# A change to a kernel

A Trainium2 kernel in raw Bass for eight cores. Each change is traced through the code before it is run; then its result is given, and at the end why.

## The inputs

From the reference program:

~~~python
D_MODEL = 1024
BATCH = 16
SEQ = 2048
DEPTH = 1
HEAD_DIM = 64
DIFF_HEADS = 4
DIFF_VDIM = 2 * HEAD_DIM
DIL_HEADS = 8
DIL_CONFIGS = ((128, 1), (512, 4), (2048, 16))
DIFF_WIDTH = DIFF_HEADS * DIFF_VDIM
DIL_WIDTH = DIL_HEADS * HEAD_DIM
MIX_WIDTH = DIFF_WIDTH + DIL_WIDTH
DIFF_QK_COLS = DIFF_HEADS * 2 * HEAD_DIM
IN_COLS = 2 * DIFF_QK_COLS + DIFF_WIDTH + 3 * DIL_WIDTH
D_FF = 2816
ROPE_THETA = 500000.0
ROPE_DIM = HEAD_DIM // 4
BLOCK = 128
EPS = 1e-5
def setup_inputs(seed: int = 0) -> dict:
    key = jax.random.key(seed)
    ks = jax.random.split(key, 20)
    f32 = jnp.float32
    def nrm(k, shape, scale):
        return jax.random.normal(k, shape, f32) * scale
    def gain(k, shape):
        return 1.0 + 0.02 * jax.random.normal(k, shape, f32)
    return {
        "x": jax.random.normal(ks[0], (BATCH, SEQ, D_MODEL), f32),
        "positions": jnp.broadcast_to(jnp.arange(SEQ, dtype=jnp.int32), (BATCH, SEQ)),
        "ffn1_norm": gain(ks[1], (DEPTH, D_MODEL)),
        "ffn1_gate": nrm(ks[2], (DEPTH, D_MODEL, D_FF), D_MODEL ** -0.5),
        "ffn1_up": nrm(ks[3], (DEPTH, D_MODEL, D_FF), D_MODEL ** -0.5),
        "ffn1_down": nrm(ks[4], (DEPTH, D_FF, D_MODEL), D_FF ** -0.5),
        "mix_norm": gain(ks[5], (DEPTH, D_MODEL)),
        "w_in": nrm(ks[6], (DEPTH, D_MODEL, IN_COLS), D_MODEL ** -0.5),
        "lambda_q1": nrm(ks[7], (DEPTH, HEAD_DIM), 0.1),
        "lambda_k1": nrm(ks[8], (DEPTH, HEAD_DIM), 0.1),
        "lambda_q2": nrm(ks[9], (DEPTH, HEAD_DIM), 0.1),
        "lambda_k2": nrm(ks[10], (DEPTH, HEAD_DIM), 0.1),
        "subln_gain": gain(ks[11], (DEPTH, DIFF_VDIM)),
        "w_out": nrm(ks[12], (DEPTH, MIX_WIDTH, D_MODEL), MIX_WIDTH ** -0.5),
        "ffn2_norm": gain(ks[13], (DEPTH, D_MODEL)),
        "ffn2_gate": nrm(ks[14], (DEPTH, D_MODEL, D_FF), D_MODEL ** -0.5),
        "ffn2_up": nrm(ks[15], (DEPTH, D_MODEL, D_FF), D_MODEL ** -0.5),
        "ffn2_down": nrm(ks[16], (DEPTH, D_FF, D_MODEL), D_FF ** -0.5),
        "final_norm": gain(ks[17], (D_MODEL,)),
    }
~~~

## The kernel

This version passes the check below. Parts that the changes do not touch are left out, as marked.

~~~python
import math
from contextlib import ExitStack
import numpy as np
import ml_dtypes
import concourse.bass as bass
import concourse.mybir as mybir
from concourse.bass_utils import run_bass_kernel_spmd
F32 = mybir.dt.float32
BF16 = mybir.dt.bfloat16
I32 = mybir.dt.int32
ALU = mybir.AluOpType
AF = mybir.ActivationFunctionType
AX = mybir.AxisListType
NCORES = 8
NSEQ = 2
D = 1024
S = 2048
DFF = 2816
NCH = DFF // 128
NT = S // 128
EPS = 1e-5
GROUPS = [range(0, 4), range(4, 8), range(8, 12), range(12, 16), range(16, 22)]
NG = len(GROUPS)
GROUP_OF = [g for g, grp in enumerate(GROUPS) for _ in grp]
NHEAD = 3
FFN_ORDER = [(c, tq) for tq in range(4) for c in range(NHEAD)] + [(c, tq) for c in range(NHEAD, NCH) for tq in range(4)]
FFN_POS = {ct: i for i, ct in enumerate(FFN_ORDER)}
NIT = len(FFN_ORDER)
LAMBDA_INIT = 0.8 - 0.6 * math.exp(-0.3 * 0)
PI = math.pi
PIC = 3.1415925
def ring_round(f, c, n):
    return f * len(range(c % n, NCH, n)) + c // n + 1
def ring_before(f, c, n):
    if c >= n:
        return f, c - n
    if f == 0:
        return None
    return f - 1, range(c % n, NCH, n)[-1]
NU = 8
PRE = 20
class Step:
    def __init__(self, u, kind, qt, m):
        self.u, self.kind, self.qt, self.m = u, kind, qt, m
        if kind == "A":
            self.jj = max(0, m - 4 * qt)
            self.width = 512 - 128 * self.jj
            self.masked = m >= 4 * qt
        else:
            self.blocks = dil_blocks(kind, qt)
            self.width = 128 * len(self.blocks)
            self.masked = True
        self.last = kind == "A" and m == 4 * qt + 3
def dil_blocks(kind, qt):
    if kind == "d1":
        return [(512 * qt + 128 * j, 512 * qt + 128 * j, 1, 4 * qt + j, j) for j in range(4)]
    if kind == "b1":
        return [(512 * qt + 128 * (j - 1), 512 * qt + 128 * j, 1, 4 * qt + j - 1, j) for j in range(4) if 4 * qt + j > 0]
    if kind == "d4":
        return [(512 * qt + r, 512 * qt + r, 4, 4 * qt + r, r) for r in range(4)]
    if kind == "b4":
        return [(512 * (qt - 1) + r, 512 * qt + r, 4, 4 * (qt - 1) + r, r) for r in range(4)]
    return [(4 * qt + r, 4 * qt + r, 16, 4 * qt + r, 4 * qt + r) for r in range(4)]
STEPS = []
# ... lines 65 to 75 left out
NS = len(STEPS)
LAG = 3
def running(flags):
    out = [0]
    for f in flags:
        out.append(out[-1] + int(f))
    return out
MASKS = running(st.masked for st in STEPS)
VALUES = running(st.kind != "d16" for st in STEPS)
TILE_OF = running(st.last for st in STEPS)
# ... lines 86 to 98 left out
FILL = fill_plan()
TURN = [None] * NS
USE_ITEM, USE_TURN, USES = {}, {}, []
# ... lines 102 to 118 left out
NUSE = len(USES)
ITEMS = running(w == "p" for w in USES)
TURNS = running(w == "t" for w in USES)
ROPE_AT = {UNIT0[0] + 20: 1}
for _u in range(1, NU - 1):
    ROPE_AT[UNIT0[_u] + (32 if _u < 4 else 13)] = _u + 1
def build_nc():
    nc = bass.Bass("TRN2", target_bir_lowering=False)
    es = ExitStack()
    def din(name, shape, dt=F32):
        return nc.dram_tensor(name, list(shape), dt, kind="ExternalInput").ap()
    x_in = din("x", [NSEQ, S, D])
    pos_in = din("positions", [NSEQ, S], I32)
    g_ffn1 = din("ffn1_norm", [1, D])
    w1g = din("ffn1_gate", [NCH, 128, D])
# ... lines 134 to 151 left out
    y_out = nc.dram_tensor("y", [NSEQ, S, D], F32, kind="ExternalOutput").ap()
    gains = (g_ffn1, g_mix, g_ffn2, g_fin)
    ffn_w = ((w1g, w1u, w1d), (w2g, w2u, w2d))
    def sb(name, shape, dt):
        return es.enter_context(nc.sbuf_tensor(name, list(shape), dt))
    x_sb = sb("x_sb", [128, NT, D], F32)
    hT = sb("hT", [128, 8, S], BF16)
    hb = sb("hb", [128, 2, D], BF16)
    junk = sb("junk", [128, D], BF16)
    ss = sb("ss", [128, 2, NT], F32)
    rstd = sb("rstd", [128, 2, NT], F32)
    ident = sb("ident", [128, 128], BF16)
    maskb = sb("maskb", [128, 256], BF16)
    onesb = sb("onesb", [128, 64], BF16)
    invf = sb("invf", [128, 2], F32)
    epsc = sb("epsc", [128, 1], F32)
    lamt = sb("lamt", [128, 4, 64], F32)
    lams = sb("lams", [128, 4], F32)
    neglam = sb("neglam", [128, 1], F32)
    gcol = sb("gcol", [128, 1], F32)
# ... lines 172 to 187 left out
    PT = U16[:, 0:4096].rearrange("p (s h t) -> p s h t", s=4, h=2)
# ... lines 189 to 194 left out
    QK = U16[:, 33824:42016].rearrange("p (s t) -> p s t", s=4)
    CS = U16[:, 42016:44064].rearrange("p (s t) -> p s t", s=2)
    RR = U16[:, 44064:46112].rearrange("p (s t) -> p s t", s=2)
    win = U16[:, 46112:52256].rearrange("p (s c f) -> p s c f", s=6, c=8)
    wout = [U16[:, 33824:37920].rearrange("p (s f) -> p s f", s=4), U16[:, 46112:50208].rearrange("p (s f) -> p s f", s=4)]
    gain_b = U16[:, 50208:52256].bitcast(F32)
    xst = U16[:, 46112:52256].bitcast(F32).rearrange("p (s f) -> p s f", s=3)
    vx = x_sb[:, 12:16, :].rearrange("p (s a) b -> p s (a b)", s=2).bitcast(BF16).rearrange("p s (d b c) -> p s d b c", d=2, b=16)
    V4, V16 = vx[:, :, 0], vx[:, :, 1]
    tmpj = junk[:].bitcast(F32).rearrange("p (j c) -> p j c", j=4)
    rt = hb[:].rearrange("p a b -> p (a b)").bitcast(F32).rearrange("p (a b) -> p a b", a=2)
    x_dram = nc.dram_tensor("x_spill", [4, 128, D], F32, kind="Internal").ap()
    v_dram = nc.dram_tensor("v_turn", [2, S, 128], BF16, kind="Internal").ap()
    pall = es.enter_context(nc.psum_tensor("pall", [128, 8, 512], F32))
    pb = [pall[:, i, :] for i in range(8)]
    pt = [[pb[i].bitcast(BF16) for i in two] for two in ((0, 1), (2, 3), (2, 3))]
    pt7 = pb[7].bitcast(BF16)
    pflat = pall[:].rearrange("p a b -> p (a b)")
    def sem(name):
        return es.enter_context(nc.semaphore(name))
    d_ident, d_xt = sem("d_ident"), [sem(f"d_xt{i}") for i in range(3)]
    d_const, d_lam, d_gain, d_wout = sem("d_const"), sem("d_lam"), sem("d_gain"), sem("d_wout")
    d_x = [sem(f"d_x{t}") for t in range(NT)]
    d_wg = [sem(f"d_wg{i}") for i in range(4)]
    d_wu = [sem(f"d_wu{i}") for i in range(4)]
    d_wd = [sem(f"d_wd{i}") for i in range(6)]
    d_pos = sem("d_pos")
    d_win = [sem(f"d_win{i}") for i in range(6)]
    d_out = [sem(f"d_out{i}") for i in range(4)]
    d_gain_f = sem("d_gain_f")
# ... lines 225 to 230 left out
    pe_u, pe_s, pe_av, pe_o = sem("pe_u"), sem("pe_s"), sem("pe_av"), sem("pe_o")
    act_sq, act_lg, act_rt, act_hT, act_silu = sem("act_sq"), sem("act_lg"), sem("act_rt"), sem("act_hT"), sem("act_silu")
    act_fsq, act_flg, act_frt = sem("act_fsq"), sem("act_flg"), sem("act_frt")
    act_lam, act_sin, act_e = sem("act_lam"), sem("act_sin"), sem("act_e")
    act_l4, act_r4, act_y, act_r = sem("act_l4"), sem("act_r4"), sem("act_y"), sem("act_r")
    act_pj = sem("act_pj")
    dve_init, dve_hb, dve_hT = sem("dve_init"), sem("dve_hb"), sem("dve_hT")
    dve_aT, dve_y, dve_rt, dve_o, dve_os = sem("dve_aT"), sem("dve_y"), sem("dve_rt"), sem("dve_o"), sem("dve_os")
    dve_one, dve_tt, dve_ro, dve_m = sem("dve_one"), sem("dve_tt"), sem("dve_ro"), sem("dve_m")
    dve_rd, dve_t, dve_q, dve_ss, dve_x = sem("dve_rd"), sem("dve_t"), sem("dve_q"), sem("dve_ss"), sem("dve_x")
    pool_an = sem("pool_an")
    def use_count(s, n):
        return s * NUSE + n + 1
    def item_made(s, u, k):
        return use_count(s, USE_ITEM[12 * u + k])
    def item_done(s, u, k):
        return s * ITEMS[NUSE] + ITEMS[USE_ITEM[12 * u + k] + 1]
    def wait_taken(e, s, n):
        if USES[n] == "p":
            e.wait_ge(act_pj, s * ITEMS[NUSE] + ITEMS[n + 1])
        else:
            e.wait_ge(dve_tt, s * TURNS[NUSE] + TURNS[n + 1])
    def values_done(s, i):
        return s * VALUES[NS] + VALUES[i + 1]
    def of_parity(s, u):
        return s * 4 + u // 2 + 1
    def dil_of_parity(s, u):
        return s * 2 + (u - 4) // 2 + 1
    GATHERS, SCATTERS = 20, 4
    block = es.enter_context(nc.Block())
    def sp_gain(e, tn):
        if tn > 0:
            e.wait_ge(dve_hb, 16 * tn)
        e.dma_start(out=gain_b if tn % 3 == 2 else gain_a, in_=gains[tn % 3].partition_broadcast(128)).then_inc(d_gain, 16)
    def sp_x(e, s, t):
        if s > 0:
            e.wait_ge(dve_os, 16 * (s - 1) + t + 1)
        e.dma_start(out=x_sb[:, t, :], in_=x_in[s, t * 128:(t + 1) * 128, :]).then_inc(d_x[t], 16)
    def sp_gather(e, s, u, qk):
        par = u % 2
        for hf in range(2):
            ts = slice(hf * 1024, (hf + 1) * 1024)
            r0 = 64 * hf + 32 * qk
            e.dma_start(out=RR[r0:r0 + 32, 0, :], in_=QK[48:80, 2 * par + qk, ts]).then_inc(d_ga[par], 16)
            for k in range(4):
                p0 = 48 + 8 * (k ^ 1)
                e.dma_start(out=RR[r0 + 8 * k:r0 + 8 * k + 8, 1, :],
                            in_=QK[p0:p0 + 8, 2 * par + qk, ts]).then_inc(d_ga[par], 16)
# ... lines 279 to 298 left out
                e.wait_ge(dve_hb, 16 * (3 * s + 2))
            if u >= 6:
                e.wait_ge(pe_av, values_done(s, UNIT0[u - 1] - 1))
            e.dma_start(out=V4[:, par].rearrange("p (m r) c -> p m (r c)", m=4),
                        in_=v_dram[par].rearrange("(m i r) c -> i m (r c)", m=4, r=4)).then_inc(d_vl[par], 16)
            e.dma_start(out=V16[:, par].rearrange("p b c -> p (b c)"),
                        in_=v_dram[par].rearrange("(i r) c -> i (r c)", r=16)).then_inc(d_vl[par], 16)
    @block.sync
    def _(e):
        sp_x(e, 0, 0)
        e.dma_start(out=ident[:], in_=c_ident).then_inc(d_ident, 16)
        sp_gain(e, 0)
        for t in range(1, 4):
            sp_x(e, 0, t)
        for a, b in ((maskb, c_mask), (invf, c_invf)):
            e.dma_start(out=a[:], in_=b).then_inc(d_const, 16)
        for i, lap in enumerate((lq1, lk1, lq2, lk2)):
            e.dma_start(out=lamt[:, i, :], in_=lap.partition_broadcast(128)).then_inc(d_lam, 16)
        e.dma_start(out=gcol[:], in_=subln.rearrange("o e -> e o")).then_inc(d_lam, 16)
        e.wait_ge(d_wu[NHEAD - 1], 16)
        for t in range(4, NT):
            sp_x(e, 0, t)
        for s in range(NSEQ):
            if s > 0:
                for k in range(4):
                    e.wait_ge(d_out[k], 16 * 4 * s)
            for hf in range(2):
                e.dma_start(out=posi[64 * hf:64 * hf + 64, :],
                            in_=pos_in[s, hf * 1024:(hf + 1) * 1024].partition_broadcast(64)).then_inc(d_pos, 16)
            sp_gain(e, 3 * s + 1)
            for b in range(12, 16):
                e.wait_ge(dve_y, ((2 * s + 1) * NG - 1) * 32 + 2 * b + 2)
                e.dma_start(out=x_dram[b - 12], in_=x_sb[:, b, :]).then_inc(d_xs, 16)
            for u in range(NU):
                sp_unit(e, s, u)
            e.wait_ge(pe_u, item_made(s, NU - 1, 11))
            sp_gain(e, 3 * s + 2)
            e.wait_ge(dve_ro, 6 * NU * (s + 1))
            e.dma_start(out=gain_f, in_=g_fin.partition_broadcast(128)).then_inc(d_gain_f, 16)
            for b in range(12, 16):
                e.wait_ge(pe_av, values_done(s, UNIT0[7 if b < 14 else 8] - 1))
                e.dma_start(out=x_sb[:, b, :], in_=x_dram[b - 12]).then_inc(d_xr[b - 12], 16)
            if s + 1 < NSEQ:
                sp_gain(e, 3 * s + 3)
                for t in range(NT):
                    if t >= 3:
                        e.wait_ge(dve_hb, 16 * (3 * s + 3) + t - 2)
                    e.dma_start(out=xst[:, t % 3, :], in_=x_in[s + 1, t * 128:(t + 1) * 128, :]).then_inc(d_xt[t % 3], 16)
            for t in range(NT):
                e.wait_ge(dve_os, 16 * s + t + 1)
                e.dma_start(out=y_out[s, t * 128:(t + 1) * 128, :], in_=ostage[:, t % 4, :]).then_inc(d_out[t % 4], 16)
                if s + 1 < NSEQ:
                    sp_x(e, s + 1, t)
        for k in range(4):
            e.wait_ge(d_out[k], 16 * 4 * NSEQ)
    def pool_gate_up(e, f, c):
        held = ring_before(f, c, 4)
        if held:
            e.wait_ge(pe_gate, held[0] * NIT + FFN_POS[held[1], 3] + 1)
        e.dma_start(out=wg_r[c % 4], in_=ffn_w[f % 2][0][c]).then_inc(d_wg[c % 4], 16)
        if held:
            e.wait_ge(pe_up, held[0] * NIT + FFN_POS[held[1], 3] + 1)
        e.dma_start(out=wu_r[c % 4], in_=ffn_w[f % 2][1][c]).then_inc(d_wu[c % 4], 16)
    def pool_down(e, f, c):
        held = ring_before(f, c, 6)
        if held:
            e.wait_ge(pe_down, (held[0] * NG + GROUP_OF[held[1]] + 1) * 32)
        e.dma_start(out=wd_r[:, c % 6], in_=ffn_w[f % 2][2][c * 128:(c + 1) * 128, :]).then_inc(d_wd[c % 6], 16)
    def pool_ffn_head(e, f):
        if f % 2:
            e.wait_ge(pe_av, VALUES[NS] * (f // 2 + 1))
        for c in range(NHEAD if f == 0 else NHEAD + 1):
            pool_gate_up(e, f, c)
    def pool_ffn_body(e, f):
        if f == 0:
            e.wait_ge(d_x[7], 16)
            pool_gate_up(e, f, NHEAD)
        for c in range(NHEAD):
            pool_down(e, f, c)
        for c in range(NHEAD, NCH):
            if c > NHEAD:
                pool_gate_up(e, f, c)
            pool_down(e, f, c)
    def pool_win(e, s, u):
        cols = (u, 4 + u, 8 + u) if u < 4 else (8 + u, 12 + u, 16 + u)
        for k, col in enumerate(cols):
            n = 3 * u + k
            if u >= 2:
                e.wait_ge(pe_u, item_made(s, u - 2, 4 * k + 3))
            e.dma_start(out=win[:, n % 6].rearrange("p c f -> p (c f)"), in_=w_in[col]).then_inc(d_win[n % 6], 16)
    def pool_scale(e, s, t):
        tg, k = 16 * s + t, t % 2
        e.wait_ge(act_r4, tg + 1)
        if t >= 2:
            e.wait_ge(pe_u, use_count(s, USE_TURN[t - 2]))
        e.tensor_tensor(out=an[:, k], in0=am[:, k], in1=rs4[:, k, :].unsqueeze(2).to_broadcast([128, 4, 128]),
                        op=ALU.mult).then_inc(pool_an, 1)
# ... lines 396 to 409 left out
    def _(e):
        pool_ffn_head(e, 0)
        for s in range(NSEQ):
            pool_ffn_body(e, 2 * s)
            pool_win(e, s, 0)
            pool_win(e, s, 1)
            pool_mixer(e, s)
            pool_ffn_head(e, 2 * s + 1)
            pool_ffn_body(e, 2 * s + 1)
            if s + 1 < NSEQ:
                pool_ffn_head(e, 2 * s + 2)
    def pe_turn(e, tn, t):
        k, i = t % 2, tn * 16 + t
        e.wait_ge(dve_hb, i + 1)
        if i == 0:
            e.wait_ge(d_ident, 16)
        if t >= 2:
            pe_hT_block(e, tn, t - 2)
        else:
            if tn % 3 == 2:
                e.wait_ge(act_e, NS * (tn // 3 + 1))
            elif tn % 3 == 1:
                e.wait_ge(dve_aT, (2 * (tn // 3) + 1) * NIT)
            elif tn > 0:
                e.wait_ge(act_silu, 2 * (tn // 3) * NIT)
        for dc in range(8):
            ins = e.transpose(pt[tn % 3][k][:, dc * 128:(dc + 1) * 128], hb[:, k, dc * 128:(dc + 1) * 128], ident[:])
        ins.then_inc(pe_tr, 1)
    def pe_hT_block(e, tn, t):
        if tn == 0:
            e.wait_ge(dve_hT, t + 1)
        else:
            e.wait_ge(act_hT, (tn - 1) * 16 + t + 1)
    def pe_gate_up(e, f, c, tq):
        it = f * NIT + FFN_POS[c, tq]
        k = it % 2
        ts = slice(tq * 512, (tq + 1) * 512)
        e.wait_ge(d_wg[c % 4], 16 * ring_round(f, c, 4))
        if it >= 2:
            e.wait_ge(act_silu, it - 1)
        for dc in range(8):
            ins = e.matmul(pb[k], lhsT=wg_r[c % 4][:, dc * 128:(dc + 1) * 128], rhs=hT[:, dc, ts], start=dc == 0, stop=dc == 7)
        ins.then_inc(pe_gate, 1)
        e.wait_ge(d_wu[c % 4], 16 * ring_round(f, c, 4))
        if it >= 2:
            e.wait_ge(dve_aT, it - 1)
        for dc in range(8):
            ins = e.matmul(pb[2 + k], lhsT=wu_r[c % 4][:, dc * 128:(dc + 1) * 128], rhs=hT[:, dc, ts], start=dc == 0, stop=dc == 7)
        ins.then_inc(pe_up, 1)
    def pe_y_block(e, f, g, b):
        grp = GROUPS[g]
        if b == 0:
            for cc in grp:
                e.wait_ge(d_wd[cc % 6], 16 * ring_round(f, cc, 6))
        if b % 4 == 0:
            e.wait_ge(dve_aT, f * NIT + max(FFN_POS[cc, b // 4] for cc in grp) + 1)
        for dh in range(2):
            yi = (f * NG + g) * 32 + b * 2 + dh
            if yi >= 4:
                e.wait_ge(dve_y, yi - 3)
            for cc in grp:
                ins = e.matmul(pb[4 + yi % 4], lhsT=aT[:, cc % 8, b * 128:(b + 1) * 128],
                               rhs=wd_r[:, cc % 6, dh * 512:(dh + 1) * 512], start=cc == grp[0], stop=cc == grp[-1])
            ins.then_inc(pe_down, 1)
    def pe_ffn_head(e, f, tn, turned):
        for tq in range(4):
            for t in range(max(turned, 4 * tq), 4 * tq + 4):
                if t == 4 * tq and tq > 0:
                    e.wait_ge(act_silu, f * NIT + FFN_POS[NHEAD - 1, tq - 1] + 1)
                pe_turn(e, tn, t)
            pe_hT_block(e, tn, 4 * tq + 3)
            if turned == NT and tq == 0:
                pe_hT_block(e, tn, NT - 1)
                if f % 2 == 1:
                    e.wait_ge(dve_o, 32 * (f // 2 + 1))
            for c in range(NHEAD):
                pe_gate_up(e, f, c, tq)
    def pe_ffn_body(e, f):
        for c in range(NHEAD, NCH):
            for tq in range(4):
                pe_gate_up(e, f, c, tq)
            g = GROUP_OF[c]
            if c == GROUPS[g][-1] and g < NG - 1:
                for b in range(NT):
                    pe_y_block(e, f, g, b)
    def pe_item(e, s, item):
# ... lines 496 to 498 left out
        w = (3 * u + kind) % 6
        bank = pb[4 + item % 4] if item < PRE else pb[7]
        if item == 0:
            e.wait_ge(dve_y, (2 * s + 1) * NG * 32)
# ... lines 503 to 508 left out
        if u == 0 and kind == 0:
            pe_hT_block(e, 3 * s + 1, 4 * idx + 3)
        if kind < 2:
            for dc in range(8):
                ins = e.matmul(bank, lhsT=win[:, w, dc, :], rhs=hT[:, dc, idx * 512:(idx + 1) * 512], start=dc == 0, stop=dc == 7)
        else:
            for b in range(4):
                t0 = idx * 512 + b * 128
                for dc in range(8):
                    ins = e.matmul(bank[:, b * 128:(b + 1) * 128], lhsT=hT[:, dc, t0:t0 + 128], rhs=win[:, w, dc, :],
                                   start=dc == 0, stop=dc == 7)
        ins.then_inc(pe_u, 1)
    def pe_turn_tile(e, s, t):
        wait_taken(e, s, USE_TURN[t] - 1)
        e.wait_ge(pool_an, 16 * s + t + 1)
        for j in range(4):
            ins = e.transpose(pt7[:, j * 128:(j + 1) * 128], an[:, t % 2, j, :], ident[:])
        ins.then_inc(pe_u, 1)
    def pe_scores(e, s, i):
        st = STEPS[i]
# ... lines 529 to 536 left out
        if st.kind == "A":
            q0 = st.qt * 512 + 128 * st.jj
            for c in range(2):
                ps = slice(64 * c, 64 * c + 64)
                ins = e.matmul(pb[2 * kp + c][:, 0:st.width], lhsT=Kt[ps, st.m * 128:(st.m + 1) * 128],
                               rhs=Qt[ps, q0:(st.qt + 1) * 512], start=True, stop=True)
        else:
            for n, (k0, q0, d, v, o) in enumerate(st.blocks):
                for h in range(2):
                    ps = slice(64 * h, 64 * h + 64)
                    ins = e.matmul(pb[2 * kp + h][:, 128 * n:128 * n + 128], lhsT=Kt[ps, k0:k0 + 127 * d + 1:d],
                                   rhs=Qt[ps, q0:q0 + 127 * d + 1:d], start=True, stop=True)
        ins.then_inc(pe_s, 1)
    def pe_values_diff(e, s, i):
        st = STEPS[i]
# ... lines 552 to 558 left out
        for j in range(st.jj, 4):
            for c in range(2):
                n = 2 * j + c
                if st.m == 0 and n % 3 == 0:
                    if t == 0:
                        wait_taken(e, s, PRE - 1)
                    else:
                        e.wait_ge(dve_q, 4 * (16 * s + t - 1) + 2 + n // 3)
                ins = e.matmul(pb[4 + n // 3][:, n % 3 * 129:n % 3 * 129 + 129],
                               lhsT=PT[:, slot, c, (j - st.jj) * 128:(j - st.jj + 1) * 128], rhs=V1[:, par, st.m, :],
                               start=st.m == 0 and n % 3 == 0, stop=False, skip_group_check=True)
        ins.then_inc(pe_av, 1)
    def pe_values_dil(e, s, i):
        st = STEPS[i]
        par, slot = st.u % 2, (s * NS + i) % 4
        t = 4 * (st.u - 4) + st.qt
        X, Y = pb[4 + 2 * (t % 2)], pb[5]
# ... lines 576 to 586 left out
        V = V1 if st.kind in ("d1", "b1") else V4
# ... lines 588 to 594 left out
        for h in range(2):
# ... lines 596 to 598 left out
            else:
                out, rhs = Y[hs, :].rearrange("p (i r) -> p r i", r=4), PT[:, slot, h, :].rearrange("p (r i) -> p r i", r=4)
            ins = e.matmul(out, lhsT=onesb[:], rhs=rhs, start=st.kind == "d1", stop=False, skip_group_check=True)
        if st.kind == "d1":
            q = slice(32 * st.qt, 32 * st.qt + 32)
# ... lines 604 to 608 left out
            for h in range(2):
                hs = slice(64 * h, 64 * h + 64)
                ins = e.matmul(Y[hs, :].rearrange("p (i r) -> p r i", r=16), lhsT=onesb[:],
                               rhs=PT16[:, h, :].rearrange("p (r i) -> p r i", r=16)[:, :, q],
                               start=False, stop=False, skip_group_check=True)
        ins.then_inc(pe_av, 1)
    def pe_mixer(e, s):
        for item in range(PRE):
# ... lines 617 to 630 left out
    def pe_out_block(e, s, b):
        if b == 0:
            e.wait_ge(d_wout, 128 * (s + 1))
            e.wait_ge(dve_tt, 16 * (s + 1))
            wait_taken(e, s, NUSE - 1)
            e.wait_ge(dve_x, 16 * (s + 1))
        for dh in range(2):
            yi = s * 32 + b * 2 + dh
            if b >= 2:
                e.wait_ge(dve_o, yi - 3)
            for j in range(8):
                ins = e.matmul(pb[4 + yi % 4], lhsT=mixT[:, j, b * 128:(b + 1) * 128],
                               rhs=wout[j // 4][:, j % 4, dh * 512:(dh + 1) * 512], start=j == 0, stop=j == 7)
            ins.then_inc(pe_o, 1)
    @block.tensor
    def _(e):
        e.wait_ge(dve_init, 1)
        for s in range(NSEQ):
            pe_ffn_head(e, 2 * s, 3 * s, 0 if s == 0 else NT)
            pe_ffn_body(e, 2 * s)
            for b in range(NT + 2):
                if b < NT:
                    pe_y_block(e, 2 * s, NG - 1, b)
                if b >= 2:
                    pe_turn(e, 3 * s + 1, b - 2)
            pe_mixer(e, s)
            for b in range(NT + 2):
                if b < NT:
                    pe_out_block(e, s, b)
                if b >= 2:
                    pe_turn(e, 3 * s + 2, b - 2)
            pe_ffn_head(e, 2 * s + 1, 3 * s + 2, NT)
            pe_ffn_body(e, 2 * s + 1)
            for b in range(NT + 1):
                if b < NT:
                    pe_y_block(e, 2 * s + 1, NG - 1, b)
                if s + 1 < NSEQ and b >= 1:
                    pe_turn(e, 3 * s + 3, b - 1)
    def act_square(e, tn, t):
        seq, w = divmod(tn, 3)
        i = tn * 16 + t
        src = x_sb[:, t, :]
        if w == 0 and seq == 0:
            e.wait_ge(d_x[t], 16)
        elif w == 0:
            src = xst[:, t % 3, :]
            e.wait_ge(d_xt[t % 3], 16 * ((seq - 1) * len(range(t % 3, NT, 3)) + t // 3 + 1))
        elif w == 1:
            e.wait_ge(dve_y, ((2 * seq + 1) * NG - 1) * 32 + 2 * t + 2)
        else:
            e.wait_ge(dve_o, seq * 32 + 2 * t + 2)
        if i >= 1:
            e.wait_ge(act_sq, i)
        if w == 2 and t == 0:
            e.wait_ge(dve_ss, 64 * (seq + 1))
        if tn > 0:
            e.wait_ge(act_lg, (tn - 1) * 16 + t + 1)
        e.activation(out=junk[:], in_=src, func=AF.Square, accum_out=ss[:, 0, t:t + 1]).then_inc(act_sq, 1)
    def act_root(e, tn, t, n):
        i = tn * 16 + t + n
        e.wait_ge(act_sq, i)
        if tn > 0:
            e.wait_ge(dve_hb, (tn - 1) * 16 + t + n)
        r = rstd[:, 0, t:t + n]
        e.activation(out=r, in_=ss[:, 0, t:t + n], func=AF.Ln, bias=epsc[:], scale=1.0 / D).then_inc(act_lg, n)
        e.wait_ge(act_lg, i)
        e.activation(out=r, in_=r, func=AF.Exp, scale=-0.5).then_inc(act_rt, n)
    def act_stat(e, tn, t):
        act_square(e, tn, t)
        act_root(e, tn, t, 1)
    def act_turn(e, tn, t):
        e.wait_ge(pe_tr, tn * 16 + t + 1)
        e.copy(out=hT[:, :, t * 128:(t + 1) * 128], in_=pt[tn % 3][t % 2].rearrange("p (c t) -> p c t", c=8)).then_inc(act_hT, 1)
    def act_final_square(e, s, t):
        i = 16 * s + t
        e.wait_ge(dve_y, (2 * s + 2) * NG * 32 - 32 + 2 * t + 2)
        if i >= 1:
            e.wait_ge(act_fsq, i)
        if t == 0:
            for k in range(2):
                e.wait_ge(d_sc[k], 64 * SCATTERS * (s + 1))
        if s > 0:
            e.wait_ge(act_flg, 16 * (s - 1) + t + 1)
        e.activation(out=junk_f, in_=x_sb[:, t, :], func=AF.Square, accum_out=ss[:, 1, t:t + 1]).then_inc(act_fsq, 1)
    def act_final_root(e, s, t, n):
        i = 16 * s + t + n
        r = rstd[:, 1, t:t + n]
        e.wait_ge(act_fsq, i)
        if s > 0:
            e.wait_ge(dve_os, 16 * (s - 1) + t + n)
        e.activation(out=r, in_=ss[:, 1, t:t + n], func=AF.Ln, bias=epsc[:], scale=1.0 / D).then_inc(act_flg, n)
        e.wait_ge(act_flg, i)
        e.activation(out=r, in_=r, func=AF.Exp, scale=-0.5).then_inc(act_frt, n)
    def act_sin_tile(e, s, ch, j):
        e.wait_ge(dve_rt, 20 * s + 10 * ch + (6 if j == 0 else 10))
        if s > 0 and ch == 0 and j == 0:
            e.wait_ge(dve_os, 16 * s)
            e.wait_ge(act_fsq, 16 * s)
        e.activation(out=CS[:, 1 - j, ch * 512:(ch + 1) * 512], in_=rope_r[:, 0, :], func=AF.Sin,
                     scale=invf[:, 1:2] if j == 0 else 1.0).then_inc(act_sin, 1)
    def act_ffn(e, f):
        for c, tq in FFN_ORDER:
            it = f * NIT + FFN_POS[c, tq]
            k = it % 2
            e.wait_ge(pe_gate, it + 1)
            if it >= 2:
                e.wait_ge(dve_aT, it - 1)
            e.activation(out=sg[:, k, :], in_=pb[k], func=AF.Silu).then_inc(act_silu, 1)
            if f == 0 and c == 0 and tq < 3:
                for t in range(4 * tq + 4, 4 * tq + 8):
                    act_square(e, 0, t)
                act_root(e, 0, 4 * tq + 4, 4)
            if f % 2 == 0 and f > 0 and FFN_POS[c, tq] < 12:
                q, r = divmod(FFN_POS[c, tq], 3)
                if r < 2:
                    act_final_square(e, f // 2 - 1, 4 * q + 2 * r)
                    act_final_square(e, f // 2 - 1, 4 * q + 2 * r + 1)
                else:
                    act_final_root(e, f // 2 - 1, 4 * q, 4)
            if f % 2 == 0 and 6 <= c < 8 and tq == 2:
                act_sin_tile(e, f // 2, c - 6, 0)
            if f % 2 == 0 and 7 <= c < 9 and tq == 0:
                act_sin_tile(e, f // 2, c - 7, 1)
    def act_exp(e, s, i):
        st = STEPS[i]
        g = s * NS + i
# ... lines 757 to 762 left out
        else:
            out = PT[:, g % 4, :, 0:st.width]
            if i >= 4:
                e.wait_ge(pe_av, values_done(s, i - 4))
        e.activation(out=out, in_=pall[:, 2 * kp:2 * kp + 2, 0:st.width], func=AF.Exp, scale=0.125).then_inc(act_e, 1)
    def act_rms(e, s, t):
        tg, k = 16 * s + t, t % 2
        e.wait_ge(dve_ss, 4 * (tg + 1))
        if tg >= 2:
            e.wait_ge(pool_an, tg - 1)
        e.activation(out=rs4[:, k, :], in_=ss4[:, k, :], func=AF.Ln, bias=epsc[:], scale=1.0 / 128).then_inc(act_l4, 1)
        e.wait_ge(act_l4, tg + 1)
        e.activation(out=rs4[:, k, :], in_=rs4[:, k, :], func=AF.Exp, scale=-0.5).then_inc(act_r4, 1)
    def act_den(e, s, i):
        t = 4 * (STEPS[i].u - 4) + STEPS[i].qt
        e.wait_ge(pe_av, values_done(s, i))
        if t >= 2:
            e.wait_ge(dve_x, 16 * s + t - 1)
        else:
            e.wait_ge(pool_an, 16 * (s + 1))
        e.activation(out=rb[:, t % 2, :], in_=pb[5], func=AF.Ln).then_inc(act_y, 1)
    def act_rec(e, s, i):
        t = 4 * (STEPS[i].u - 4) + STEPS[i].qt
        e.wait_ge(act_y, 16 * s + t + 1)
        e.activation(out=rb[:, t % 2, :], in_=rb[:, t % 2, :], func=AF.Exp, scale=-1.0).then_inc(act_r, 1)
    def act_item(e, s, n):
        u, k = divmod(n, 12)
        kind, idx = divmod(k, 4)
        bank = pb[4 + n % 4] if n < PRE else pb[7]
        e.wait_ge(pe_u, item_made(s, u, k))
        if kind < 2:
            e.copy(out=QK[:, 2 * (u % 2) + kind, idx * 512:(idx + 1) * 512], in_=bank).then_inc(act_pj, 1)
        else:
            e.copy(out=V1[:, u % 2, 4 * idx:4 * idx + 4, 0:128], in_=bank.rearrange("p (b c) -> p b c", b=4)).then_inc(act_pj, 1)
    def act_mixer(e, s):
        for item in range(PRE):
# ... lines 799 to 802 left out
                act_den(e, s, i - LAG - 1)
            if i < NS:
                act_exp(e, s, i)
            if ends:
                act_rec(e, s, i - LAG - 1)
            if i < NS and FILL[i] is not None:
                act_item(e, s, FILL[i])
            if i >= 6 and STEPS[i - 6].kind == "A" and STEPS[i - 6].last:
                act_rms(e, s, 4 * STEPS[i - 6].u + STEPS[i - 6].qt)
    @block.scalar
    def _(e):
        e.wait_ge(dve_init, 1)
        for t in range(4):
            act_stat(e, 0, t)
        e.wait_ge(dve_init, 3)
        e.activation(out=lams[:, 2:4], in_=lams[:, 0:2], func=AF.Exp).then_inc(act_lam, 1)
        for s in range(NSEQ):
            act_ffn(e, 2 * s)
            for b in range(NT + 2):
                if b < NT:
                    act_stat(e, 3 * s + 1, b)
                if b >= 2:
                    act_turn(e, 3 * s + 1, b - 2)
            act_mixer(e, s)
            for b in range(NT + 2):
                if b < NT:
                    act_stat(e, 3 * s + 2, b)
                if b >= 2:
                    act_turn(e, 3 * s + 2, b - 2)
            act_ffn(e, 2 * s + 1)
            if s + 1 < NSEQ:
                for b in range(NT + 2):
                    if b < NT:
                        act_stat(e, 3 * s + 3, b)
                    if b >= 2:
                        act_turn(e, 3 * s + 3, b - 2)
            else:
                for b in range(NT):
                    act_final_square(e, s, b)
                    act_final_root(e, s, b, 1)
    def dve_norm_block(e, tn, t):
        k, i = t % 2, tn * 16 + t
        e.wait_ge(act_rt, i + 1)
        if t == 0:
            e.wait_ge(d_gain, 16 * (tn + 1))
        if t >= 2:
            e.wait_ge(pe_tr, i - 1)
        src = xst[:, t % 3, :] if tn % 3 == 0 and tn > 0 else x_sb[:, t, :]
        e.scalar_tensor_tensor(out=hb[:, k, :], in0=src, scalar=rstd[:, 0, t:t + 1],
                               in1=gain_b if tn % 3 == 2 else gain_a,
                               op0=ALU.mult, op1=ALU.mult).then_inc(dve_hb, 1)
    def dve_turn(e, tn, t):
        e.wait_ge(pe_tr, tn * 16 + t + 1)
        e.tensor_copy(out=hT[:, :, t * 128:(t + 1) * 128],
                      in_=pt[tn % 3][t % 2].rearrange("p (c t) -> p c t", c=8)).then_inc(dve_hT, 1)
    def dve_y_block(e, f, g, b):
        for dh in range(2):
            yi = (f * NG + g) * 32 + b * 2 + dh
            xs = x_sb[:, b, dh * 512:(dh + 1) * 512]
            e.wait_ge(pe_down, yi + 1)
            if yi >= 32:
                e.wait_ge(dve_y, yi - 31)
            if f % 2 == 0 and g == 0:
                e.wait_ge(d_x[b], 16 * (f // 2 + 1))
            e.scalar_tensor_tensor(out=xs, in0=pb[4 + yi % 4], scalar=0.5, in1=xs, op0=ALU.mult, op1=ALU.add).then_inc(dve_y, 1)
    def dve_gate(e, f, c, tq):
        it = f * NIT + FFN_POS[c, tq]
        k = it % 2
        e.wait_ge(act_silu, it + 1)
        e.wait_ge(pe_up, it + 1)
        if c >= 8:
            e.wait_ge(pe_down, (f * NG + GROUP_OF[c - 8]) * 32 + 8 * (tq + 1))
        e.tensor_tensor(out=aT[:, c % 8, tq * 512:(tq + 1) * 512], in0=sg[:, k, :], in1=pb[2 + k], op=ALU.mult).then_inc(dve_aT, 1)
    def dve_final(e, s, t):
        e.wait_ge(act_frt, 16 * s + t + 1)
        if t == 0:
            e.wait_ge(d_gain_f, 16 * (s + 1))
        if t >= 4:
            e.wait_ge(d_out[t % 4], 16 * (4 * s + t // 4))
        e.scalar_tensor_tensor(out=ostage[:, t % 4, :], in0=x_sb[:, t, :], scalar=rstd[:, 1, t:t + 1], in1=gain_f,
                               op0=ALU.mult, op1=ALU.mult).then_inc(dve_os, 1)
    def dve_final_part(e, f, it):
        q, r = divmod(it - 3, 3)
        if f % 2 == 0 and f > 0 and 0 <= q < 4 and r < 2:
            dve_final(e, f // 2 - 1, 4 * q + 2 * r)
            dve_final(e, f // 2 - 1, 4 * q + 2 * r + 1)
    def dve_ffn_head(e, f, tn, turned):
        for tq in range(4):
            for t in range(max(turned, 4 * tq), 4 * tq + 5):
                if t < min(NT, 4 * tq + 4):
                    dve_norm_block(e, tn, t)
                if t > max(turned, 4 * tq):
                    dve_turn(e, tn, t - 1)
            if f == 0 and tq == 0:
                dve_lambda(e)
            for c in range(NHEAD):
                dve_gate(e, f, c, tq)
                dve_final_part(e, f, FFN_POS[c, tq])
    def dve_ffn_body(e, f):
        for c in range(NHEAD, NCH):
            for tq in range(4):
                dve_gate(e, f, c, tq)
                dve_final_part(e, f, FFN_POS[c, tq])
                if f % 2 == 0 and 6 <= c < 8:
                    dve_table(e, f // 2, c - 6, tq)
            g = GROUP_OF[c]
            if c == GROUPS[g][-1] and g < NG - 1:
                for b in range(NT):
                    dve_y_block(e, f, g, b)
# ... lines 912 to 937 left out
    def dve_wrap(e, n):
        r_, m_ = rope_r[:, 0, :], rope_r[:, 1, :]
        e.wait_ge(dve_rt, n)
        e.tensor_scalar(out=m_, in0=r_, scalar1=PIC, scalar2=-2 * PI, op0=ALU.is_gt, op1=ALU.mult).then_inc(dve_rt, 1)
        e.wait_ge(dve_rt, n + 1)
        e.tensor_tensor(out=r_, in0=r_, in1=m_, op=ALU.add).then_inc(dve_rt, 1)
        e.wait_ge(dve_rt, n + 2)
        e.tensor_scalar(out=r_, in0=r_, scalar1=-PIC, scalar2=PIC, op0=ALU.max, op1=ALU.min).then_inc(dve_rt, 1)
    def dve_turned(e, s, t):
        h, tq = divmod(t, 4)
        e.wait_ge(pe_u, use_count(s, USE_TURN[t]))
        e.tensor_scalar(out=mixT[:, h, tq * 512:(tq + 1) * 512], in0=pt7[:, 0:512], scalar1=gcol[:, 0:1], scalar2=None,
                        op0=ALU.mult).then_inc(dve_tt, 1)
# ... lines 951 to 965 left out
    def dve_mask(e, s, i):
        st = STEPS[i]
        e.wait_ge(act_e, s * NS + i + 1)
        nb = 1 if st.kind == "A" else len(st.blocks)
        if st.kind == "d16":
            v = PT16[:, :, 512 * st.qt:512 * (st.qt + 1)]
        else:
            v = PT[:, (s * NS + i) % 4, :, 0:128 * nb]
        v = v.rearrange("p h (n q) -> p h n q", q=128)
        mk = maskb[:, 128:256] if st.kind in ("b1", "b4") else maskb[:, 0:128]
        e.tensor_tensor(out=v, in0=v, in1=mk.unsqueeze(1).unsqueeze(1).to_broadcast([128, 2, nb, 128]),
                        op=ALU.mult).then_inc(dve_m, 1)
# ... lines 978 to 985 left out
        def sums(n):
            return 2048 + 512 * (n // 3) + 129 * (n % 3)
# ... lines 988 to 1010 left out
    def dve_div(e, s, i):
        st = STEPS[i]
        t = 4 * (st.u - 4) + st.qt
        e.wait_ge(act_r, 16 * s + t + 1)
        e.tensor_tensor(out=mixT[:, st.u, st.qt * 512:(st.qt + 1) * 512], in0=pb[4 + 2 * (t % 2)], in1=rb[:, t % 2, :],
                        op=ALU.mult).then_inc(dve_x, 1)
    def dve_mixer(e, s):
# ... lines 1018 to 1031 left out
    def dve_out_block(e, s, b):
        for dh in range(2):
            yi = s * 32 + b * 2 + dh
            xs = x_sb[:, b, dh * 512:(dh + 1) * 512]
            e.wait_ge(pe_o, yi + 1)
            if b >= 12:
                e.wait_ge(d_xr[b - 12], 16 * (s + 1))
            e.tensor_tensor(out=xs, in0=pb[4 + yi % 4], in1=xs, op=ALU.add).then_inc(dve_o, 1)
    def dve_lambda(e):
        e.wait_ge(d_lam, 80)
        e.tensor_tensor(out=lamt[:, 0, :], in0=lamt[:, 0, :], in1=lamt[:, 1, :], op=ALU.mult)
        e.tensor_tensor(out=lamt[:, 2, :], in0=lamt[:, 2, :], in1=lamt[:, 3, :], op=ALU.mult)
        e.tensor_scalar(out=gcol[:], in0=gcol[:], scalar1=1.0 - LAMBDA_INIT, scalar2=None, op0=ALU.mult).then_inc(dve_init, 1)
        e.wait_ge(dve_init, 2)
        e.reduce_sum(out=lams[:, 0:1], in_=lamt[:, 0, :], axis=AX.X)
        e.reduce_sum(out=lams[:, 1:2], in_=lamt[:, 2, :], axis=AX.X).then_inc(dve_init, 1)
        e.wait_ge(act_lam, 1)
        e.tensor_tensor(out=lams[:, 0:1], in0=lams[:, 3:4], in1=lams[:, 2:3], op=ALU.subtract).then_inc(dve_init, 1)
        e.wait_ge(dve_init, 4)
        e.tensor_scalar(out=neglam[:], in0=lams[:, 0:1], scalar1=-LAMBDA_INIT, scalar2=None, op0=ALU.add).then_inc(dve_init, 1)
        e.wait_ge(dve_init, 5)
    @block.vector
    def _(e):
        e.memset(onesb[:], 1.0)
        e.memset(epsc[:], EPS).then_inc(dve_init, 1)
        for s in range(NSEQ):
            dve_ffn_head(e, 2 * s, 3 * s, 0 if s == 0 else NT)
            dve_ffn_body(e, 2 * s)
            for b in range(NT + 1):
                if b < NT:
                    dve_y_block(e, 2 * s, NG - 1, b)
                if b >= 1:
                    dve_norm_block(e, 3 * s + 1, b - 1)
            dve_mixer(e, s)
            for b in range(NT + 1):
                if b < NT:
                    dve_out_block(e, s, b)
                if b >= 1:
                    dve_norm_block(e, 3 * s + 2, b - 1)
            dve_ffn_head(e, 2 * s + 1, 3 * s + 2, NT)
            dve_ffn_body(e, 2 * s + 1)
            for b in range(NT):
                dve_y_block(e, 2 * s + 1, NG - 1, b)
                if s + 1 < NSEQ:
                    dve_norm_block(e, 3 * s + 3, b)
                elif b >= 1:
                    dve_final(e, s, b - 1)
            if s + 1 == NSEQ:
                dve_final(e, s, NT - 1)
    es.close()
    return nc
def make_consts():
    invf = np.zeros((128, 2), np.float32)
    inv = np.exp(-math.log(500000.0) * np.arange(8, dtype=np.float32) * 2.0 / 16).astype(np.float32)
# ... lines 1086 to 1098 left out
def make_in_maps(inputs):
# ... lines 1100 to 1120 left out
    for c in range(NCORES):
        m = dict(w)
        m.update(consts)
        m["x"] = np.ascontiguousarray(x[c * NSEQ:(c + 1) * NSEQ])
        m["positions"] = np.ascontiguousarray(pos[c * NSEQ:(c + 1) * NSEQ])
        maps.append(m)
    return maps
def kernel(**inputs):
    nc = build_nc()
    maps = make_in_maps(inputs)
    res = run_bass_kernel_spmd(nc, maps, core_ids=list(range(NCORES)))
    return np.concatenate([np.asarray(r["y"]) for r in res.results], axis=0).astype(np.float32)
~~~

## The check

Each version is built for the chip and then run in the instruction-level simulator with its race detector on. The run must end, and the outputs must be finite and agree with the reference within bounds. A version can fail by a data race, a semaphore race, a deadlock, NaN or inf, wrong values, a read of memory that it has not written, or a refusal by the build. The simulator fills memory that was never written with NaN and refuses most reads of bytes that still belong to an earlier tile.

## Change 1, to the kernel above

~~~diff
--- before.py
+++ after.py
@@ -19,7 +19,7 @@
 NCH = DFF // 128
 NT = S // 128
 EPS = 1e-5
-GROUPS = [range(0, 4), range(4, 8), range(8, 12), range(12, 16), range(16, 22)]
+GROUPS = [range(0, 6), range(6, 10), range(10, 16), range(16, 22)]
 NG = len(GROUPS)
 GROUP_OF = [g for g, grp in enumerate(GROUPS) for _ in grp]
 NHEAD = 3
@@ -207,7 +207,7 @@
     v_dram = nc.dram_tensor("v_turn", [2, S, 128], BF16, kind="Internal").ap()
     pall = es.enter_context(nc.psum_tensor("pall", [128, 8, 512], F32))
     pb = [pall[:, i, :] for i in range(8)]
-    pt = [[pb[i].bitcast(BF16) for i in two] for two in ((0, 1), (2, 3), (2, 3))]
+    pt = [[pb[i].bitcast(BF16) for i in two] for two in ((4, 5), (2, 3), (2, 3))]
     pt7 = pb[7].bitcast(BF16)
     pflat = pall[:].rearrange("p a b -> p (a b)")
     def sem(name):
@@ -310,14 +310,14 @@
         sp_gain(e, 0)
         for t in range(1, 4):
             sp_x(e, 0, t)
+        e.wait_ge(d_wu[NHEAD - 2], 16)
+        for t in range(4, NT):
+            sp_x(e, 0, t)
         for a, b in ((maskb, c_mask), (invf, c_invf)):
             e.dma_start(out=a[:], in_=b).then_inc(d_const, 16)
         for i, lap in enumerate((lq1, lk1, lq2, lk2)):
             e.dma_start(out=lamt[:, i, :], in_=lap.partition_broadcast(128)).then_inc(d_lam, 16)
         e.dma_start(out=gcol[:], in_=subln.rearrange("o e -> e o")).then_inc(d_lam, 16)
-        e.wait_ge(d_wu[NHEAD - 1], 16)
-        for t in range(4, NT):
-            sp_x(e, 0, t)
         for s in range(NSEQ):
             if s > 0:
                 for k in range(4):
@@ -347,7 +347,10 @@
             for t in range(NT):
                 e.wait_ge(dve_os, 16 * s + t + 1)
                 e.dma_start(out=y_out[s, t * 128:(t + 1) * 128, :], in_=ostage[:, t % 4, :]).then_inc(d_out[t % 4], 16)
-                if s + 1 < NSEQ:
+                if s + 1 < NSEQ and t >= 8:
+                    sp_x(e, s + 1, t - 8)
+            if s + 1 < NSEQ:
+                for t in range(8, NT):
                     sp_x(e, s + 1, t)
         for k in range(4):
             e.wait_ge(d_out[k], 16 * 4 * NSEQ)
@@ -367,12 +370,15 @@
     def pool_ffn_head(e, f):
         if f % 2:
             e.wait_ge(pe_av, VALUES[NS] * (f // 2 + 1))
+        if f == 0:
+            e.wait_ge(d_x[2], 16)
         for c in range(NHEAD if f == 0 else NHEAD + 1):
             pool_gate_up(e, f, c)
     def pool_ffn_body(e, f):
         if f == 0:
-            e.wait_ge(d_x[7], 16)
+            e.wait_ge(d_x[11], 16)
             pool_gate_up(e, f, NHEAD)
+            e.wait_ge(d_x[NT - 1], 16)
         for c in range(NHEAD):
             pool_down(e, f, c)
         for c in range(NHEAD, NCH):
@@ -471,14 +477,20 @@
                 ins = e.matmul(pb[4 + yi % 4], lhsT=aT[:, cc % 8, b * 128:(b + 1) * 128],
                                rhs=wd_r[:, cc % 6, dh * 512:(dh + 1) * 512], start=cc == grp[0], stop=cc == grp[-1])
             ins.then_inc(pe_down, 1)
-    def pe_ffn_head(e, f, tn, turned):
+    def pe_first_head(e):
         for tq in range(4):
-            for t in range(max(turned, 4 * tq), 4 * tq + 4):
-                if t == 4 * tq and tq > 0:
-                    e.wait_ge(act_silu, f * NIT + FFN_POS[NHEAD - 1, tq - 1] + 1)
-                pe_turn(e, tn, t)
-            pe_hT_block(e, tn, 4 * tq + 3)
-            if turned == NT and tq == 0:
+            if tq < 3:
+                for t in range(4 * tq, 4 * tq + 4):
+                    pe_turn(e, 0, t)
+            pe_hT_block(e, 0, 4 * tq + 3)
+            for c in range(NHEAD):
+                pe_gate_up(e, 0, c, tq)
+                if tq == 2:
+                    for t in ((12,), (13, 14), (15,))[c]:
+                        pe_turn(e, 0, t)
+    def pe_ffn_head(e, f, tn):
+        for tq in range(4):
+            if tq == 0:
                 pe_hT_block(e, tn, NT - 1)
                 if f % 2 == 1:
                     e.wait_ge(dve_o, 32 * (f // 2 + 1))
@@ -646,7 +658,10 @@
     def _(e):
         e.wait_ge(dve_init, 1)
         for s in range(NSEQ):
-            pe_ffn_head(e, 2 * s, 3 * s, 0 if s == 0 else NT)
+            if s == 0:
+                pe_first_head(e)
+            else:
+                pe_ffn_head(e, 2 * s, 3 * s)
             pe_ffn_body(e, 2 * s)
             for b in range(NT + 2):
                 if b < NT:
@@ -659,7 +674,7 @@
                     pe_out_block(e, s, b)
                 if b >= 2:
                     pe_turn(e, 3 * s + 2, b - 2)
-            pe_ffn_head(e, 2 * s + 1, 3 * s + 2, NT)
+            pe_ffn_head(e, 2 * s + 1, 3 * s + 2)
             pe_ffn_body(e, 2 * s + 1)
             for b in range(NT + 1):
                 if b < NT:
@@ -736,10 +751,14 @@
             if it >= 2:
                 e.wait_ge(dve_aT, it - 1)
             e.activation(out=sg[:, k, :], in_=pb[k], func=AF.Silu).then_inc(act_silu, 1)
-            if f == 0 and c == 0 and tq < 3:
-                for t in range(4 * tq + 4, 4 * tq + 8):
+            if f == 0 and (c, tq) in ((2, 0), (0, 1), (2, 1)):
+                t0 = 4 + 4 * ((2, 0), (0, 1), (2, 1)).index((c, tq))
+                for t in range(t0, t0 + 4):
                     act_square(e, 0, t)
-                act_root(e, 0, 4 * tq + 4, 4)
+                act_root(e, 0, t0, 4)
+            if f == 0 and (c, tq) == (NHEAD + 1, 0):
+                e.wait_ge(dve_init, 3)
+                e.activation(out=lams[:, 2:4], in_=lams[:, 0:2], func=AF.Exp).then_inc(act_lam, 1)
             if f % 2 == 0 and f > 0 and FFN_POS[c, tq] < 12:
                 q, r = divmod(FFN_POS[c, tq], 3)
                 if r < 2:
@@ -814,8 +833,6 @@
         e.wait_ge(dve_init, 1)
         for t in range(4):
             act_stat(e, 0, t)
-        e.wait_ge(dve_init, 3)
-        e.activation(out=lams[:, 2:4], in_=lams[:, 0:2], func=AF.Exp).then_inc(act_lam, 1)
         for s in range(NSEQ):
             act_ffn(e, 2 * s)
             for b in range(NT + 2):
@@ -886,15 +903,44 @@
         if f % 2 == 0 and f > 0 and 0 <= q < 4 and r < 2:
             dve_final(e, f // 2 - 1, 4 * q + 2 * r)
             dve_final(e, f // 2 - 1, 4 * q + 2 * r + 1)
-    def dve_ffn_head(e, f, tn, turned):
+    def dve_first_head(e):
+        for t in range(5):
+            if t < 4:
+                dve_norm_block(e, 0, t)
+            if t > 0:
+                dve_turn(e, 0, t - 1)
+        for c in range(NHEAD):
+            dve_gate(e, 0, c, 0)
+        for t in range(4, 9):
+            if t < 8:
+                dve_norm_block(e, 0, t)
+            if t > 4:
+                dve_turn(e, 0, t - 1)
+        dve_gate(e, 0, 0, 1)
+        dve_norm_block(e, 0, 8)
+        dve_norm_block(e, 0, 9)
+        dve_gate(e, 0, 1, 1)
+        dve_gate(e, 0, 2, 1)
+        for t in range(8, 12):
+            dve_turn(e, 0, t)
+            if t < 10:
+                dve_norm_block(e, 0, t + 2)
+        dve_norm_block(e, 0, 12)
+        dve_gate(e, 0, 0, 2)
+        dve_norm_block(e, 0, 13)
+        dve_turn(e, 0, 12)
+        dve_norm_block(e, 0, 14)
+        dve_gate(e, 0, 1, 2)
+        dve_turn(e, 0, 13)
+        dve_norm_block(e, 0, 15)
+        dve_turn(e, 0, 14)
+        dve_gate(e, 0, 2, 2)
+        dve_turn(e, 0, 15)
+        for c in range(NHEAD):
+            dve_gate(e, 0, c, 3)
+        dve_lambda(e)
+    def dve_ffn_head(e, f):
         for tq in range(4):
-            for t in range(max(turned, 4 * tq), 4 * tq + 5):
-                if t < min(NT, 4 * tq + 4):
-                    dve_norm_block(e, tn, t)
-                if t > max(turned, 4 * tq):
-                    dve_turn(e, tn, t - 1)
-            if f == 0 and tq == 0:
-                dve_lambda(e)
             for c in range(NHEAD):
                 dve_gate(e, f, c, tq)
                 dve_final_part(e, f, FFN_POS[c, tq])
@@ -1055,7 +1101,10 @@
         e.memset(onesb[:], 1.0)
         e.memset(epsc[:], EPS).then_inc(dve_init, 1)
         for s in range(NSEQ):
-            dve_ffn_head(e, 2 * s, 3 * s, 0 if s == 0 else NT)
+            if s == 0:
+                dve_first_head(e)
+            else:
+                dve_ffn_head(e, 2 * s)
             dve_ffn_body(e, 2 * s)
             for b in range(NT + 1):
                 if b < NT:
@@ -1068,7 +1117,7 @@
                     dve_out_block(e, s, b)
                 if b >= 1:
                     dve_norm_block(e, 3 * s + 2, b - 1)
-            dve_ffn_head(e, 2 * s + 1, 3 * s + 2, NT)
+            dve_ffn_head(e, 2 * s + 1)
             dve_ffn_body(e, 2 * s + 1)
             for b in range(NT):
                 dve_y_block(e, 2 * s + 1, NG - 1, b)
~~~

### Trace

1. The diff, hunk by hunk.
- `GROUPS`: five groups become four (6, 4, 6, 6), so `NG` = 4. This touches aT slots `c % 8`, wd_r slots `c % 6`, and the counts of `pe_down` and `dve_y`.
- `pt[0]`: PSUM banks 0, 1 become 4, 5, for turns with `tn % 3 == 0` (tn = 0 and 3).
- SP: x tiles 4..15 move ahead of the constants, behind `d_wu[1]` instead of `d_wu[2]`; reloads of x for sequence 1 lag by 8 tiles.
- Pool: new waits on `d_x[2]`, `d_x[11]` and `d_x[15]`.
- PE: `pe_first_head` is new; `pe_ffn_head` loses its turns.
- ACT: squares move to after (2,0), (0,1), (2,1). The lambda Exp moves from before `act_ffn` to after the Silu of (c, tq) = (4, 0).
- DVE: `dve_first_head` is new, with `dve_lambda(e)` at its end; `dve_ffn_head` loses its turns.

2. Groups and rings. Does an aT slot get rewritten early? `dve_gate` for c=8 waits on `pe_down` of group 0 (c-8=0), and PE issues group 0 after c=5. c=14 waits on group 1 (c-8=6), issued after c=9. c=18 waits on group 2 (c-8=10), issued after c=15. Each is issued before the gate that needs it. In wd_r, c=6 waits for 32 (group 0), c=12 for 64, c=16 for 96; all the weights of each awaited group are issued earlier on Pool. A group of 6 fits 6 slots. The printed `dve_y` counts are formed from `NG`, so they move with it.

3. SP and Pool at the start. Is there a cycle? Pool waits `d_x[2]`, which SP issues before its wait on `d_wu[1]`. Pool then loads c=0..2, which meets `d_wu[1]`; SP issues x4..15, and these meet `d_x[11]` and `d_x[15]`. The chain ends. The lagged reload `sp_x(e, s+1, t-8)` waits `dve_os` for t-7, already met at t; tiles 8..15 follow afterwards.

4. First head, tq = 0 and 1. DVE: norms 0..3 with turns 0..3, then gates it=0..2 (`dve_aT` = 3). ACT does squares 4..7 after Silu it=2. Norm 4 waits `act_rt` 5; norms 4..7 and turns 4..7 pair with PE turns 4..7. Gate (0,1) gives `dve_aT` = 4. Norms 8 and 9 need `act_rt` 9 and 10, which come after Silu it=3, and `pe_tr` 7 and 8, already there. Gates (1,1) and (2,1) bring `dve_aT` to 6. PE's gate it=5 waits `dve_aT` 4, which is met.

5. First head, tq = 2 and 3. DVE turn 8 waits `pe_tr` 9, and PE turn 8 needs hb 9 (norm 8) and `dve_hT` 7. Turn 10 needs PE turn 10, which needs hb 11; norm 10 follows DVE turn 8. Norm 12 needs `act_rt` 13, from the root after Silu it=5. PE turn 12 comes after gate (0,2), and needs hb 13; norm 12 precedes DVE's gate (0,2). PE turns 13 and 14 need hb 14 and 15, from norms 13 and 14, before DVE gate (1,2). PE turn 15 needs hb 16, before DVE gate (2,2). `pe_hT_block(e, 0, 15)` waits `dve_hT` 16, met by DVE turn 15. The three gates of tq=3 then run, so `dve_aT` reaches 12 and the head itself does not stall. Banks 4, 5 hold only tn=0 transposes here, read before group 0's products, since that wait for `dve_hT` 16 precedes them.

6. The lambda exchange. After the twelfth gate DVE enters `dve_lambda`. `e.wait_ge(d_lam, 80)` is met: five loads of 16 follow x on SP, with no further wait. `dve_init` goes to 2 and then 3 after the two `reduce_sum`. Next stands `e.wait_ge(act_lam, 1)`. Who increments `act_lam`, and can that engine get there?

7. Only ACT does: `if f == 0 and (c, tq) == (NHEAD + 1, 0)`, that is c=4, tq=0. FFN_ORDER has 4×3 = 12 head entries, then c=3 at positions 12..15, so (4,0) is it=16. Before each Silu ACT runs `if it >= 2: e.wait_ge(dve_aT, it - 1)`.
- it=12: needs `dve_aT` 11; 12 is there, so it passes.
- it=13: needs 12; passes.
- it=14: needs 13. The thirteenth increment is DVE's gate (3,0), in `dve_ffn_body`, called only after `dve_first_head` returns, so after `dve_lambda`.

ACT therefore stops at it=14, two entries short of the Exp, while DVE stands at `wait_ge(act_lam, 1)`. Each engine has its own instruction stream and the overview page of the Trainium skill says they synchronize only through semaphores; the VectorE and ScalarE queues are strict FIFO (its PSUM page), so a later gate cannot slip past the wait.

8. Could another path release either? PE's gate it=14 waits `act_silu` 13 and can finish; its up half waits `dve_aT` 13 and stops too. Pool and SP do not increment `dve_aT` or `act_lam` in any printed line; DVE's gates are the increments of `dve_aT`. The old code put the Exp before `act_ffn`, where no `dve_aT` wait stood before it; the moved Exp has three extra Silu waits (it=14, 15, 16) in front. The cycle is closed on every schedule: DVE waits for `act_lam`, ACT for `dve_aT`.

9. Remaining place: tn=3 in banks 4, 5. At the end of s=0 PE runs `pe_y_block(e, 1, NG-1, b)` on `pb[4 + yi % 4]`, then `pe_turn(e, 3, b-1)`. At b=2 y uses banks 4 and 5, after turn 0 wrote bank 4. That y product waits only on `dve_y`; no line makes it wait for ACT's `act_turn(3, 0)`. Turn 1 then writes bank 5 behind hb of t=1, which DVE makes before its read of y for b=2. Both are unordered accesses to one bank, a second fault.

10. Left-out lines (`pe_mixer`, `act_mixer`, `dve_mixer` and others) lie after the first FFN and cannot release step 7, which all-printed lines decide.

11. Weighing: the bank 4/5 race sits at the end of the first sequence, far beyond the stall. The lambda cycle is met in the first FFN, at it=14, and is certain. The forecast is that the run stops with ACT and DVE waiting on each other.

Verdict before the run: it deadlocks (chance of passing: 2 in 100).

### Result

The version deadlocked.

~~~text
DeadlockException: Deadlock detected!
simulate(): machine quiescent with 5 timeline(s) still parked — deadlock:
  Core 0: DVE waits for ACT, ACT waits for DVE.
  Core 0: DVE is stuck at I-29044 (EventSemaphore, just before kernel.py:1095): act_lam (Sem179) is 0 and must be >= 1. ACT I-24699 (Activation, kernel.py:761) would add 1, but comes 9 instructions after I-24690, where ACT is stuck.
  Core 0: ACT is stuck at I-24690 (EventSemaphore, just before kernel.py:753): dve_aT (Sem190) is 12 and must be >= 13. DVE I-29051 (TensorTensor, kernel.py:892) would add 1, but comes 7 instructions after I-29044, where DVE is stuck; 339 more instructions would add to it.
  Core 0: PL is stuck at I-782 (EventSemaphore, just before kernel.py:369): pe_down (Sem166) is 0 and must be >= 32. PE I-2122 (Matmult, kernel.py:477) would add 1, but comes 201 instructions after I-1921, where PE is stuck; 511 more instructions would add to it.
  Core 0: SP is stuck at I-76 (EventSemaphore, just before kernel.py:331): dve_y (Sem191) is 0 and must be >= 122. DVE I-29087 (TensorScalarPtr, kernel.py:884) would add 1, but comes 43 instructions after I-29044, where DVE is stuck; 511 more instructions would add to it.
  Core 0: PE is stuck at I-1921 (EventSemaphore, just before kernel.py:463): dve_aT (Sem190) is 12 and must be >= 13. DVE I-29051 (TensorTensor, kernel.py:892) would add 1, but comes 7 instructions after I-29044, where DVE is stuck; 339 more instructions would add to it.
~~~

## Trying a fix

Steps 6 and 7 found it: DVE waits for `act_lam` 1 in `dve_lambda`; ACT, at it=14, waits for `dve_aT` 13 with 12 there. The Exp must precede that wait; (NHEAD, 0), it=12, does. Step 9's tn=3 bank fault is mended too, with banks 0, 1.

~~~diff
--- before.py
+++ after.py
@@ -208,5 +208,5 @@
     pall = es.enter_context(nc.psum_tensor("pall", [128, 8, 512], F32))
     pb = [pall[:, i, :] for i in range(8)]
-    pt = [[pb[i].bitcast(BF16) for i in two] for two in ((4, 5), (2, 3), (2, 3))]
+    pt = [[pb[i].bitcast(BF16) for i in two] for two in ((4, 5), (2, 3), (2, 3), (0, 1), (2, 3), (2, 3))]
     pt7 = pb[7].bitcast(BF16)
     pflat = pall[:].rearrange("p a b -> p (a b)")
@@ -440,5 +440,5 @@
                 e.wait_ge(act_silu, 2 * (tn // 3) * NIT)
         for dc in range(8):
-            ins = e.transpose(pt[tn % 3][k][:, dc * 128:(dc + 1) * 128], hb[:, k, dc * 128:(dc + 1) * 128], ident[:])
+            ins = e.transpose(pt[tn][k][:, dc * 128:(dc + 1) * 128], hb[:, k, dc * 128:(dc + 1) * 128], ident[:])
         ins.then_inc(pe_tr, 1)
     def pe_hT_block(e, tn, t):
@@ -716,5 +716,5 @@
     def act_turn(e, tn, t):
         e.wait_ge(pe_tr, tn * 16 + t + 1)
-        e.copy(out=hT[:, :, t * 128:(t + 1) * 128], in_=pt[tn % 3][t % 2].rearrange("p (c t) -> p c t", c=8)).then_inc(act_hT, 1)
+        e.copy(out=hT[:, :, t * 128:(t + 1) * 128], in_=pt[tn][t % 2].rearrange("p (c t) -> p c t", c=8)).then_inc(act_hT, 1)
     def act_final_square(e, s, t):
         i = 16 * s + t
@@ -757,5 +757,5 @@
                     act_square(e, 0, t)
                 act_root(e, 0, t0, 4)
-            if f == 0 and (c, tq) == (NHEAD + 1, 0):
+            if f == 0 and (c, tq) == (NHEAD, 0):
                 e.wait_ge(dve_init, 3)
                 e.activation(out=lams[:, 2:4], in_=lams[:, 0:2], func=AF.Exp).then_inc(act_lam, 1)
@@ -872,5 +872,5 @@
         e.wait_ge(pe_tr, tn * 16 + t + 1)
         e.tensor_copy(out=hT[:, :, t * 128:(t + 1) * 128],
-                      in_=pt[tn % 3][t % 2].rearrange("p (c t) -> p c t", c=8)).then_inc(dve_hT, 1)
+                      in_=pt[tn][t % 2].rearrange("p (c t) -> p c t", c=8)).then_inc(dve_hT, 1)
     def dve_y_block(e, f, g, b):
         for dh in range(2):
~~~

Silu it=12 needs `dve_aT` 11 and `pe_gate` 13, neither behind `dve_lambda`, so the Exp runs and DVE goes on. For tn=3 the wait for `act_silu` 2 * NIT frees banks 0 and 1, as before the change; tn=0 keeps 4 and 5. The new groups' slot and count arithmetic holds in the printed lines. The risk left is a left-out line that indexes `pt` or assumes the old groups, and a fault that the early stop hid. Chance of passing: 86 in 100.

The patched version passed the check.

The run confirms that the Exp's move and the `pt` edits together build and pass; the patched version was not run on a chip. Moving the Exp to it=12 cures the cycle. The `pt[tn]` lines were not tested alone, and no run reached the bank conflict of step 9, so their need rests on the code; in `dve_turn`, called with tn=0, the edit changes nothing. Given up are the Exp's place at (4, 0) and banks 4, 5 for tn=3.

## Why change 1 failed

Engines synchronize only through semaphores, as the overview page of the Trainium skill states, so an increment must stand ahead of every wait on its own engine that depends on its receiver's later work. Before the change the Exp stood before `act_ffn`, with no `dve_aT` wait before it. A chip would hang too (not run).

The trace in hindsight. Step 7 decided it, and the message agrees, the Exp coming 9 instructions after the stop.

Step 4 is false at "PE's gate it=5 waits `dve_aT` 4": the gate half waits for `act_silu` 4, and the up half waits for `dve_aT` 4. Both are met, so nothing turned on it.

Step 8 is false at "three extra Silu waits (it=14, 15, 16) in front": fifteen `dve_aT` waits (it=2 to 16) precede the moved Exp; three of them ask for more than 12.

Step 10 is false at "lie after the first FFN" for one of its "others": `dve_table` is called at c=6 and 7 inside it, though still after the stall.

Step 9's bank 4/5 conflict follows from printed lines but was not reached in the failing run. The patched version lacks it: `pt[3]` is banks 0 and 1. No verdict rested on left-out lines.

To carry over. When a handshake between two in-order engines is moved within a software-pipelined loop, count the loop semaphore at the waiter and compare it with every wait the signalling engine must pass before its increment.
